# A change to a kernel

A Trainium2 kernel in Tile. Each change is traced through the code before it is run; then its result is given, and at the end why.

## The inputs

From the reference program:

~~~python
D_MODEL = 1024
BATCH = 1
SEQ = 256
DEPTH = 2
GRID_W = 64
CTX_LEN = 256
EPS = 1e-6
DEEPNORM_ALPHA = (2 * DEPTH) ** 0.25
DEEPNORM_BETA = (8 * DEPTH) ** -0.25
RET_HEADS = 8
RET_DK = 64
RET_DV = 128
RET_CHUNK = 128
RET_W = RET_HEADS * RET_DV
ATT_HEADS = 16
ATT_KV_HEADS = 4
ATT_DH = 64
ATT_W = ATT_HEADS * ATT_DH
Q_BLOCK = 128
ROPE_THETA = 10000.0
CONV_CH = 1024
CONV_K = 31
N_EXPERTS = 64
TOP_K = 8
N_GROUPS = 8
TOPK_GROUPS = 4
D_EXPERT = 256
D_SHARED = 256
ROUTED_SCALE = 2.5
MOE_BLOCK = 128
N_BRANCHES = 3
SPLIT_SIZES = (RET_HEADS * RET_DK, RET_HEADS * RET_DK, RET_W, RET_W,
               ATT_W, ATT_KV_HEADS * ATT_DH, ATT_KV_HEADS * ATT_DH,
               2 * CONV_CH, N_BRANCHES * D_MODEL)
D_IN = sum(SPLIT_SIZES)
kernel_name = 'hybrid_dit_retention_gqa_conformer_moe'
~~~

The reference program's inputs, by name, type and shape:

~~~text
x: float32 [1, 256, 1024]
c: float32 [1, 1024]
ctx: float32 [1, 256, 1024]
c_ctx: float32 [1024]
w_ada: float32 [2, 1024, 6144]
b_ada: float32 [2, 6144]
w_in: float32 [2, 1024, 9728]
ret_decay_logit: float32 [2, 2, 8]
att_q_norm: float32 [2, 64]
att_k_norm: float32 [2, 64]
conv_dw: float32 [2, 31, 1024]
conv_db: float32 [2, 1024]
conv_ln_g: float32 [2, 1024]
conv_ln_b: float32 [2, 1024]
w_ret_o: float32 [2, 1024, 1024]
w_att_o: float32 [2, 1024, 1024]
w_conv_o: float32 [2, 1024, 1024]
w_out: float32 [2, 1024, 1024]
ln1_g: float32 [2, 1024]
ln1_b: float32 [2, 1024]
w_router: float32 [2, 1024, 64]
router_bias: float32 [2, 64]
w_exp_gate: float32 [2, 64, 1024, 256]
w_exp_up: float32 [2, 64, 1024, 256]
w_exp_down: float32 [2, 64, 256, 1024]
w_sh_gate: float32 [2, 1024, 256]
w_sh_up: float32 [2, 1024, 256]
w_sh_down: float32 [2, 256, 1024]
ln2_g: float32 [2, 1024]
ln2_b: float32 [2, 1024]
~~~

## The kernel

This version passes the check below. Parts that the changes do not touch are left out, as marked.

~~~python
import numpy as np
from contextlib import ExitStack, contextmanager, nullcontext
import concourse.bass as bass
import concourse.tile as tile
from concourse import mybir
from concourse.bass import ds
from concourse.hw_specs import get_activation_tables
F32 = mybir.dt.float32
FR = mybir.dt.float32r
BF = mybir.dt.bfloat16
I32 = mybir.dt.int32
AF = mybir.ActivationFunctionType
OP = mybir.AluOpType
AX = mybir.AxisListType
PSUM = bass.MemoryType.PSUM
DRAM = bass.MemoryType.DRAM
D = 1024
T = 256
L = 2
EPS = 1e-6
ALPHA = (2 * L) ** 0.25
NE = 64
BIG = 3.0e38
LOWP = 300
GLOW = 300
EARLY = ((), (0,1,2,3))
QLOW = 350
POOL_CONV = {0: (), 1: ()}
MIX_WEIGHTS = {0: (0, 0), 1: (1, 1)}
SHARE = {'ret': (1, 2), 'merge': (0, 0), 'att': (2, 2), 'out': 0, 'ada': 1, 'shared': 0}
LN_EXP = list(get_activation_tables("")).index("natural_log_exp_and_others")
GROUPS = {0: ((0, 1), (2, 3)), 1: ((0,), (1,))}
CAPS = {0: [240, 204, 168, 164, 160, 152, 148, 144, 140, 128, 124, 120, 120, 116, 112, 112, 108, 104, 100, 100, 92, 92, 88,
# ... lines 34 to 38 left out
def spread(caps):
    kind = [(c > 64) + (c > 128) for c in caps]
    return sorted(range(NE), key=lambda s: ((kind[:s].count(kind[s]) + 0.5) / kind.count(kind[s]), s))
def blocks(cap):
    return [cap] if cap <= 128 else [128, cap - 128]
_C = {}
_off = 0
# ... lines 46 to 50 left out
NCONST = _off
S_RQ, S_RK, S_RV, S_RG, S_AQ, S_AK, S_AV, S_CU, S_GT = 0, 2, 4, 8, 12, 16, 17, 18, 26
def body(ctx, tc, A, out, dbg=None):
    nc = tc.nc
    pe, act, dve, pool, sp = nc.tensor, nc.scalar, nc.vector, nc.gpsimd, nc.sync
    def mkpool(name, bufs, space=None):
        kw = {} if space is None else {"space": space}
        return ctx.enter_context(tc.tile_pool(name=name, bufs=bufs, **kw))
    consts = mkpool("consts", 1)
# ... lines 60 to 62 left out
    def dump(name, ap):
        if dbg is not None and name in dbg:
            sp.dma_start(dbg[name], ap)
    nchunk = [0]
    def hilo(hi, lo, src, eng=dve):
        act.activation(hi, src, AF.Copy)
        eng.tensor_tensor(lo, src, hi, op=OP.subtract)
    WP, turns = [], {"raw": 0, "parts": 0}
    share = [0]
    @contextmanager
    def split_on_pool(every):
        share.append(share[0])
        share[0] = every
        yield
        share[0] = share.pop()
    @contextmanager
    def weight_pool(name, raw, parts, own=False):
        with tc.tile_pool(name=name, bufs=1, reuse_waits="tile") as p:
            WP.append(dict(pool=p, raw=raw, parts=parts, own=own))
            yield
            WP.pop()
    def buffer(kind):
        scopes = [w for w in WP if w["own"]] if kind == "raw" else []
        scopes = scopes or WP
        i = turns[kind] % sum(w[kind] for w in scopes)
        turns[kind] += 1
        for w in scopes:
            if i < w[kind]:
                return w["pool"], w[kind]
            i -= w[kind]
    def load(ap):
        p, n = buffer("raw")
        w = p.tile([128, 2048], F32, name="raw", tag="raw", bufs=n)
        sp.dma_start(w, ap)
        return w
    def piece(w, j, nk):
        p, n = buffer("parts")
        hi, lo = (p.tile([128, 1024], FR, name=z, tag=z, bufs=n) for z in ("whi", "wlo"))
        nchunk[0] += 1
        hilo(hi, lo, w[:, j * 1024:j * 1024 + 1024], pool if share[0] and nchunk[0] % share[0] == 0 else dve)
        return tuple(z.rearrange("p (k n) -> p k n", k=nk) for z in (hi, lo))
    def chunk(ap, nk):
        w = load(ap) if isinstance(ap, bass.AP) else ap
        return [piece(w, j, nk) for j in range(2)]
    def slab(ap):
        return chunk(ap, 4)
    def w_ada(l, j):
        return A["w_ada"][l * 24 + j]
    cv = consts.tile([128, 8, 2], F32, name="cv")
    sp.dma_start(cv, A["cond"].rearrange("p (k n) -> p k n", k=8))
    FIRST = (0, 4, 1, 5, 2, 6, 3, 7)
# ... lines 114 to 117 left out
    cst = consts.tile([128, NCONST], F32, name="cst")
    sp.dma_start(cst, A["consts"])
    def C(n, p=128):
        o, w = _C[n]
        return cst[:p, o:o + w]
    ident = C("ident")
    mean_d = consts.tile([128, 128], F32, name="mean_d")
    dve.memset(mean_d, 1.0 / D)
    mean_e = consts.tile([128, 128], F32, name="mean_e")
    dve.memset(mean_e, 1.0 / 128)
    ones_b = consts.tile([128, 128], BF, name="ones_b")
    dve.memset(ones_b, 1.0)
    upper_b = consts.tile([128, 128], BF, name="upper_b")
    dve.tensor_scalar(upper_b, C("iota"), C("eid"), None, op0=OP.is_gt)
    eps = consts.tile([128, 1], F32, name="eps")
# ... lines 133 to 135 left out
    def bank(tag="mm", bufs=4):
        return ps.tile([128, 512], F32, name=tag, tag=tag, bufs=bufs)
    def mm(o, a, b, start, stop):
        ops = []
        for x, y in zip(a, b):
            ops += [(x[0], y[0]), (x[0], y[1])]
            if len(x) == 2:
                ops.append((x[1], y[0]))
        for i, (l_, r_) in enumerate(ops):
            pe.matmul(o, l_, r_, start=start and i == 0, stop=stop and i == len(ops) - 1)
    def rsqrt_small(P, o, var, n):
        v, a = (P.tile(list(o.shape), F32, name=z, tag="rs_" + z, bufs=2) for z in ("v", "a"))
        dve.tensor_scalar(v, var, n, EPS, op0=OP.mult, op1=OP.add)
        dve.tensor_scalar(o.bitcast(I32), v.bitcast(I32), 1, None, op0=OP.logical_shift_right)
        dve.tensor_scalar(o.bitcast(I32), o.bitcast(I32), -1.0, 1597463007.0, op0=OP.mult, op1=OP.add)
        for _ in range(3):
            dve.tensor_tensor(a, o, o, op=OP.mult)
            dve.scalar_tensor_tensor(a, a, -0.5, v, op0=OP.mult, op1=OP.mult)
            dve.scalar_tensor_tensor(o, a, 1.5, o, op0=OP.add, op1=OP.mult)
    def ln_exp_set():
        tc.keep_in_program_order(act.add_instruction(mybir.InstLoadActFuncSet(
            name=nc.get_next_instruction_name(), engine=mybir.EngineType.Activation, act_func_set_id=LN_EXP, ins=[], outs=[])))
    def rsqrt(o, var, n):
        act.activation(o, var, AF.Ln, bias=eps[:o.shape[0]], scale=n)
        act.activation(o, o, AF.Exp, scale=-0.5)
    act.activation(cv, cv, AF.Silu)
    cv2 = consts.tile([128, 8, 4], FR, name="cv2")
    hilo(cv2[:, :, 0:2], cv2[:, :, 2:4], cv)
    cv4 = consts.tile([128, 8, 4], F32, name="cv4")
    dve.memset(cv4, 0.0)
    dve.tensor_copy(cv4[:, :, 0:2], cv)
    modrow = dr.tile([L, 6, 16, 128], F32, name="modrow")
    modT = consts.tile([128, L, 6, 8, 2], F32, name="modT")
    bT_ada = consts.tile([128, L, 6, 8], F32, name="bT_ada")
# ... lines 170 to 172 left out
    lnT = consts.tile([128, L * 4, 8], F32, name="lnT")
    sp.dma_start(lnT, A["lnT"].rearrange("p (i k) -> p i k", k=8))
    hb = consts.tile([128, 16, 512], FR, name="hb")
    def ada(l, chunks, loaded=(), split=True):
        def modulation(j, r):
            m, k0 = j // 4, 2 * (j % 4)
            q = bank("aux", 2)
            for i in range(2):
                pe.matmul(q[:, 2 * i:2 * i + 2], r[:, i * 128:i * 128 + 128], C("sel", 4), start=True, stop=True)
            dve.tensor_tensor(modT[:, l, m, k0:k0 + 2], q[:, :4].rearrange("p (a b) -> p a b", a=2),
                              bT_ada[:, l, m, k0:k0 + 2, None].to_broadcast([128, 2, 2]), op=OP.add)
            done[m] = done.get(m, 0) + 1
            if m > 1 and done[m] == 4:
                q = bank("aux", 2)
                pe.transpose(q[:16, :128], modT[:, l, m].rearrange("p k w -> p (k w)"), ident)
                s = wk.tile([16, 128], F32, name="adasum", tag="adasum")
                act.activation(s, q[:16, :128], AF.Copy)
                act.dma_start(modrow[l, m], s)
        done = {}
        last = None
        for i, j in enumerate(chunks):
            w = loaded[i] if i < len(loaded) else load(w_ada(l, j))
            p = bank()
            r = wk.tile([4, 256], F32, name="adarow", tag="adarow", bufs=4)
            if split:
                w = slab(w)
                for k in range(8):
                    wh, wl = (z[:, k % 4] for z in w[k // 4])
                    pe.matmul(p[:4, :256], cv2[:, k], wh, start=k == 0, stop=False)
                    pe.matmul(p[:2, :256], cv2[:, k, 0:2], wl, start=False, stop=k == 7)
            else:
                for k in range(8):
                    pe.matmul(p[:4, :256], cv4[:, k], w[:, k * 256:k * 256 + 256], start=k == 0, stop=k == 7)
            act.activation(r, p[:4, :256], AF.Copy)
            if last:
                modulation(*last)
            last = j, r
        modulation(*last)
    def bcast(P, ap, name, bufs=1):
        t = P.tile([128, D], F32, name=name, tag=name, bufs=bufs)
        sp.dma_start(t, ap.to_broadcast([128, D]))
        return t
    def mod_b(P, l, m, who, bufs=1):
        t = P.tile([128, D], F32, name=f"mod{m}", tag=f"mod{m}", bufs=bufs)
        ap = modrow[l:l + 1, m].rearrange("o (k w) c -> o w k c", w=2)[:, who]
        sp.dma_start(t.rearrange("p (k c) -> p k c", c=128), ap.to_broadcast([128, 8, 128]))
        return t
    lg = consts.tile([128, L * 16], F32, name="lg")
    sp.dma_start(lg, A["decay"].to_broadcast([128, L * 16]))
    e_, s_, s2, t_ = (consts.tile([128, L * 16], F32, name=n) for n in ("e_", "s_", "s2", "t_"))
# ... lines 223 to 235 left out
    lgx = consts.tile([128, 3, L * 8], F32, name="lgx")
# ... lines 237 to 241 left out
    h2d = dr.tile([512, D], F32, name="h2d")
    yd = dr.tile([512 + 128, D], F32, name="yd")
    gd = dr.tile([2, 8, 128, 512], F32, name="gd")
    xd = dr.tile([512, D], F32, name="xd")
    x1d = dr.tile([512, D], F32, name="x1d")
    def actt(name):
        return wk.tile([128, 512], F32, name=name, tag="act", bufs=3)
    def pool_of(name, side=None):
        return tc.tile_pool(name=name, bufs=1, reuse_waits="tile", side=side)
    def after_norm(l, m, ln):
        f = wk.tile([128, 2, 8, 2], F32, name="fuse", tag="fuse", bufs=1)
        g, b = (lnT[:, ln + i, :, None].to_broadcast([128, 8, 2]) for i in range(2))
        dve.tensor_tensor(f[:, 0], modT[:, l, m + 1], g, op=OP.mult)
        dve.tensor_tensor(f[:, 1], modT[:, l, m + 1], b, op=OP.mult)
        dve.tensor_tensor(f[:, 1], f[:, 1], modT[:, l, m], op=OP.add)
        return f[:, 0], f[:, 1]
    def enter(x, w, mod, hi, lo):
        for c in range(2):
            p = bank("tr", 2)
            h_ = actt("h_")
            for k in range(4):
                ks = slice(k * 128, k * 128 + 128)
                pe.transpose(p[:, ks], x[:, c * 512 + k * 128:c * 512 + k * 128 + 128], ident)
            for k in range(4):
                ks = slice(k * 128, k * 128 + 128)
                f, b = (z[:, 4 * c + k, w:w + 1] for z in mod)
                if k % 2:
                    dve.tensor_scalar(h_[:, ks], p[:, ks], f, b, op0=OP.mult, op1=OP.add)
                else:
                    act.activation(h_[:, ks], p[:, ks], AF.Identity, bias=b, scale=f)
            hilo(hi[:, 4 * c:4 * c + 4], lo[:, 4 * c:4 * c + 4], h_.rearrange("p (k n) -> p k n", k=4))
    def enter_mix(x, t, mod):
        ts = slice(t * 128, t * 128 + 128)
        enter(x, t // 2, mod, hb[:, 0:8, ts], hb[:, 8:16, ts])
    def row(name):
        return wk.tile([128, D], F32, name=name, tag="row", bufs=4)
    h4 = lambda z: z.rearrange("p a (h e) -> p a h e", e=64)
    def rope(P, o, src):
        nh = src.shape[2]
        c_ = cosT[:, :, None, :].to_broadcast([128, 2, nh, 32])
        s__ = sinT[:, :, None, :].to_broadcast([128, 2, nh, 32])
        x1, x2 = src[:, :, :, 0:32], src[:, :, :, 32:64]
        for o_, y1, y2, op in ((o[:, :, :, 0:32], c_, s__, OP.subtract), (o[:, :, :, 32:64], s__, c_, OP.add)):
            tmp = P.tile([128, 2, nh, 32], F32, name="rtmp", tag="rtmp", bufs=2)
            dve.tensor_tensor(o_, x1, y1, op=OP.mult)
            dve.tensor_tensor(tmp, x2, y2, op=OP.mult)
            dve.tensor_tensor(o_, o_, tmp, op=op)
    def mix(l):
        hT = [(hb[:, k], hb[:, 8 + k]) for k in range(8)]
        NQ = 512 if l == 0 else T
        NT = NQ // 128
        NS = NQ // T
        B2 = 1 if l == 0 else 2
        def wi(s):
            return slab(A["w_in"][l * 38 + s])
        def wo(i, s):
            return slab(A["w_o"][(l * 4 + i) * 4 + s])
        def projT(w, n):
            o = [bank(), bank()]
            for h in range(2):
                for c in range(2):
                    mm(o[c][:, :n], [tuple(z[:, k, c * 128:c * 128 + 128] for z in w[h]) for k in range(4)],
                       [tuple(z[:, :n] for z in hT[4 * h + k]) for k in range(4)], h == 0, h == 1)
            return o
        def proj(w, src, nt):
            o = [bank().rearrange("p (a b) -> p a b", a=2) for _ in range(nt // 2)]
            for t in range(nt):
                for h in range(2):
                    mm(o[t // 2][:, t % 2], [tuple(z[:, t * 128:t * 128 + 128] for z in src[4 * h + k]) for k in range(4)],
                       [tuple(z[:, k] for z in w[h]) for k in range(4)], h == 0, h == 1)
            return o
        merged, early = [], set()
        with pool_of(f"mix{l}") as M:
            def newT():
                return [tuple(M.tile([128, NQ], FR, name="bT", tag="bT", bufs=16) for _ in range(2)) for _ in range(8)]
            def gates(br, s, ahead=False):
                gate = projT(wi(S_GT + br * 4 + s), NQ)
                sg = []
                for i in range(2):
                    sg.append(actt("sg")[:, :NQ])
                    act.activation(sg[i], gate[i][:, :NQ], AF.Copy if ahead else AF.Sigmoid)
                    if ahead:
                        act.dma_start(gd[br, 2 * s + i, :, :NQ], sg[i])
                        early.add((br, s))
                return sg
# ... lines 327 to 376 left out
    def norm(x_):
        st = wk.tile([128, 2, 6], F32, name="bst", tag="bst")
        mv, v, y, a = (wk.tile([128, n], F32, name=z, tag=z) for z, n in (("mv", 2), ("nv", 1), ("ny", 1), ("na", 1)))
        for i in range(2):
            dve.bn_stats(st[:, i], x_[:, i * 512:i * 512 + 512])
        dve.bn_aggr(mv, st)
        dve.tensor_scalar(v, mv[:, 1:2], EPS, None, op0=OP.add)
        dve.tensor_scalar(y.bitcast(I32), v.bitcast(I32), 1, None, op0=OP.logical_shift_right)
        dve.tensor_scalar(y.bitcast(I32), y.bitcast(I32), -1.0, 1597463007.0, op0=OP.mult, op1=OP.add)
        for three in (3.0, 12.0, 768.0):
            dve.scalar_tensor_tensor(a, y, y, v, op0=OP.mult, op1=OP.mult)
            dve.scalar_tensor_tensor(y, a, -three, y, op0=OP.add, op1=OP.mult)
        dve.tensor_scalar(y, y, -1.0 / 8192, None, op0=OP.mult)
        dve.tensor_scalar(x_, x_, mv[:, 0:1], y, op0=OP.subtract, op1=OP.mult)
    def conv(l, P, NQ, NS, proj_t, newT):
        cpk = P.tile([128, 8, 34], F32, name="cpk")
# ... lines 393 to 395 left out
        def conv_tile(t):
# ... lines 397 to 400 left out
            G = P.tile([128, NS, T + 30], F32, name="G", tag="G", bufs=2)
# ... lines 402 to 404 left out
            y = P.tile([128, NQ], F32, name="cy", tag="cy", bufs=8)
# ... lines 406 to 410 left out
        def conv_norm():
# ... lines 412 to 420 left out
            rs = P.tile([128, NQ], F32, name="crs")
# ... lines 422 to 426 left out
        def conv_out(bT):
            for t in range(8):
                hilo(bT[t][0], bT[t][1], ys[t])
            return bT
        return conv_tile, conv_norm, conv_out
    def retention(l, P, NQ, NS, NT, B2, proj_r, proj_t, bT):
        delta = C("delta").rearrange("p (j i) -> p j i", j=2)
        def two(name, dt=F32):
            return P.tile([128, 2, T], dt, name=name, tag=name, bufs=2)
# ... lines 436 to 452 left out
        for half in range(2):
            qT, kT = [], []
            for s0, nt, dst in ((S_RQ, NT, qT), (S_RK, 4, kT)):
# ... lines 456 to 460 left out
                for pr in range(2):
# ... lines 462 to 464 left out
                    hi = P.tile([128, nt * 128], FR, name="rqk", tag=f"rqk{s0}", bufs=4)
                    lo = P.tile([128, nt * 128], FR, name="rqk", tag=f"rqk{s0}", bufs=4)
                    hilo(hi[:, :nt * 128], lo[:, :nt * 128], p[:, :nt * 128])
                    dst.append((hi, lo))
            for pr in range(2):
                vb = proj_r(S_RV + half * 2 + pr, 4)
                vh, vl = (wk.tile([128, 4, 256], FR, name=n, tag="row", bufs=4) for n in ("vh", "vl"))
# ... lines 472 to 475 left out
                for hh in range(2):
                    rgs.append(P.tile([128, NQ], F32, name="rg", tag="rg", bufs=2))
                    act.activation(rgs[hh], gt[hh][:, :NQ], AF.Silu)
                ln_exp_set()
                for hh in range(2):
# ... lines 481 to 502 left out
                    y = P.tile([128, NQ], F32, name="ry", tag="ry", bufs=2)
# ... lines 504 to 517 left out
    def attention(l, P, NQ, NS, NT, B2, proj_r, bT):
        nrm = P.tile([128, 2, 64], F32, name="nrm")
        sp.dma_start(nrm.rearrange("p a e -> p (a e)"), A["qk_norm"][l:l + 1].to_broadcast([128, 128]))
        dve.tensor_scalar(nrm[:, 0], nrm[:, 0], 0.125, None, op0=OP.mult)
        def heads(s, nt, which):
            bs = [h4(b) for b in proj_r(s, nt)]
            nb = len(bs)
            z = P.tile([128, 4, 256], F32, name="z", tag="z", bufs=2)
            zn = P.tile([128, 512], F32, name="P", tag="P", bufs=4).rearrange("p (a n) -> p a n", a=2)
            ss, rr = (P.tile([128, 2, 2, 4], F32, name=n, tag=n, bufs=2) for n in ("ss", "rr"))
# ... lines 528 to 538 left out
        def turned(z, pr, nt, n, tag, bufs):
            p = bank("tr", 2)
            for t in range(nt):
                pe.transpose(p[:, t * 128:t * 128 + 128], z[:, t, pr * 128:pr * 128 + 128], ident)
            hi = P.tile([128, n], FR, name=tag, tag=tag, bufs=bufs)
            lo = P.tile([128, n], FR, name=tag, tag=tag, bufs=bufs)
            hilo(hi, lo, p[:, :n])
            return hi, lo
# ... lines 547 to 549 left out
        vh = P.tile([128, 4, 256], FR, name="avh")
        vl = P.tile([128, 4, 256], FR, name="avl")
        for i in range(2):
            hilo(vh[:, 2 * i:2 * i + 2], vl[:, 2 * i:2 * i + 2], vb[i])
        def queries(s):
            z = heads(S_AQ + s, NT, 0)
            return [turned(z, pr, NT, NQ, "aqT", 8) for pr in range(2)]
        qT = {0: queries(0)}
        for s in range(4):
            g = s // 2
            for pr in range(2):
# ... lines 561 to 567 left out
                for w in range(NS):
# ... lines 569 to 571 left out
                    for hh in range(2):
                        o = 64 * hh
                        pth = P.tile([128, 4, T], FR, name="pth", tag="pth", bufs=2)
                        ptl = P.tile([128, 4, T], FR, name="ptl", tag="ptl", bufs=2)
                        for qt in range(2):
# ... lines 577 to 580 left out
                            st = P.tile([128, 2], F32, name="st", tag="st", bufs=4)
                            dve.tensor_reduce(st[:, 0:1], s_p, axis=AX.X, op=OP.max, negate=True)
                            pr_ = P.tile([128, 512], F32, name="P", tag="P", bufs=4)[:, :nk * 128]
# ... lines 584 to 587 left out
                            for j in range(nk):
                                pe.transpose(tp[:, j * 128:j * 128 + 128], pr_[:, j * 128:j * 128 + 128], ident)
                            hilo(pth[:, :nk, qt * 128:qt * 128 + 128], ptl[:, :nk, qt * 128:qt * 128 + 128],
                                 tp[:, :nk * 128].rearrange("p (j q) -> p j q", q=128))
                        vs = slice(g * 128, g * 128 + 128)
                        mm(ob[:, hh], [(vh[:, k0 + k, vs], vl[:, k0 + k, vs]) for k in range(nk)],
                           [(pth[:, k], ptl[:, k]) for k in range(nk)], True, True)
                    for hh in range(2):
                        o = 64 * hh
                        qs = slice(w * T, w * T + T)
                        hilo(dst[0][o:o + 64, qs], dst[1][o:o + 64, qs], ob[o:o + 64, hh])
    def moe(l, merged, x_src):
        NT = 4 if l == 0 else 2
        NQ = NT * 128
        NS = NT // 2
        caps = CAPS[l]
        seq = spread(caps)
        with pool_of(f"moe{l}") as K, ExitStack() as es:
            def keep(name, shape, dt=F32):
                return K.tile(shape, dt, name=name)
# ... lines 608 to 611 left out
            tokens = es.enter_context(ExitStack())
            S = tokens.enter_context(pool_of(f"tokens{l}", "right"))
            routing = es.enter_context(ExitStack())
            R = routing.enter_context(pool_of(f"route{l}"))
            def rt(name, shape, dt=F32):
                return R.tile(shape, dt, name=name)
            mT = [(hb[:, k, :NQ], hb[:, 8 + k, :NQ]) for k in range(8)]
            for k in range(8):
                hilo(mT[k][0], mT[k][1], merged[k])
            mod = after_norm(l, 3, 4 * l)
            gb, bb = bcast(R, A["ln"][l, 0:1], "lng"), bcast(R, A["ln"][l, 1:2], "lnb")
            wr = actt("wr")
            sp.dma_start(wr, A["w_router"][l])
            w2 = rt("w2", [128, 8, 128], FR)
            hilo(w2[:, :, 0:64], w2[:, :, 64:128], wr.rearrange("p (k n) -> p k n", k=8))
            rb = rt("rb", [128, 64])
            sp.dma_start(rb, A["router_bias"][l:l + 1].to_broadcast([128, 64]))
            h2T = [[S.tile([128, 8, 128], FR, name=f"h2T{t}{z}") for z in range(2)] for t in range(NT)]
            sc, sel, m, gate = (rt(n, [128, NT, 64]) for n in ("sc", "sel", "m", "gate"))
            mb = rt("mb", [128, NT, 64], BF)
            gateT = rt("gateT", [64, NQ])
            def choose(t):
                lgp = bank("aux", 2)
                for k in range(8):
                    pe.matmul(lgp[:, 0:128], h2T[t][0][:, k], w2[:, k], start=k == 0, stop=False)
                    pe.matmul(lgp[:, 0:64], h2T[t][1][:, k], w2[:, k, 0:64], start=False, stop=k == 7)
                lg2 = R.tile([128, 64], F32, name="lg2", tag="lg2", bufs=2)
                act.activation(lg2, lgp[:, 64:128], AF.Copy)
                dve.tensor_tensor(sc[:, t], lgp[:, 0:64], lg2, op=OP.add)
                act.activation(sc[:, t], sc[:, t], AF.Sigmoid)
                dve.tensor_tensor(sel[:, t], sc[:, t], rb, op=OP.add)
                top, gs, gt, gm, et, gsum = (R.tile([128, n], F32, name=z, tag=z, bufs=2) for z, n in (
                    ("top", 64), ("gs", 8), ("gt", 8), ("gm", 8), ("et", 8), ("gsum", 1)))
                top = top.rearrange("p (g e) -> p g e", e=8)
                for g in range(8):
                    dve.max(top[:, g], sel[:, t, g * 8:g * 8 + 8])
                dve.tensor_tensor(gs, top[:, :, 0], top[:, :, 1], op=OP.add)
                dve.max(gt, gs)
                dve.memset(gt[:, 4:8], BIG)
                dve.match_replace(gm, gt, gs, -BIG)
                dve.tensor_scalar(gm, gm, -BIG, None, op0=OP.is_equal)
                kept = gm[:, :, None].to_broadcast([128, 8, 8])
                sel8 = sel[:, t].rearrange("p (g e) -> p g e", e=8)
                dve.tensor_tensor(sel8, sel8, kept, op=OP.mult)
                dve.tensor_scalar(gm, gm, 1.0, BIG, op0=OP.subtract, op1=OP.mult)
                dve.tensor_tensor(sel8, sel8, kept, op=OP.add)
                dve.max(et, sel[:, t])
                dve.match_replace(m[:, t], et, sel[:, t], BIG)
                dve.tensor_tensor(m[:, t], m[:, t], sel[:, t], op=OP.not_equal)
                dve.tensor_copy(mb[:, t], m[:, t])
                dve.tensor_tensor(gate[:, t], sc[:, t], m[:, t], op=OP.mult)
                dve.tensor_reduce(gsum, gate[:, t], axis=AX.X, op=OP.add)
                dve.reciprocal(gsum, gsum)
                dve.tensor_scalar(gate[:, t], gate[:, t], 2.5, gsum, op0=OP.mult, op1=OP.mult)
                p = bank("tr", 2)
                pe.transpose(p[:64, :128], gate[:, t], ident)
                act.activation(gateT[:, t * 128:t * 128 + 128], p[:64, :128], AF.Copy)
            def project(g):
                o = {t: [bank(), bank()] for t in g}
                def part(t, s, w):
                    for h in range(2):
                        mm(o[t][s // 2][:, s % 2 * 256:s % 2 * 256 + 256],
                           [tuple(z[:, t * 128:t * 128 + 128] for z in mT[4 * h + k]) for k in range(4)],
                           [tuple(z[:, k] for z in w[h]) for k in range(4)], h == 0, h == 1)
                for s in range(4):
                    w = slab(A["w_o"][(l * 4 + 3) * 4 + s])
                    for t in g:
                        part(t, s, w)
                return o
            with split_on_pool(SHARE["out"]):
                xr = {}
                for g in GROUPS[l]:
                    w = g[0] // 2
                    g2 = mod_b(R, l, 2, w)
                    for t in g:
                        xr[t] = row("xr")
                        sp.dma_start(xr[t], x_src[t * 128:t * 128 + 128])
                    o = project(g)
                    for t in g:
                        x = xr[t]
                        for c in range(2):
                            cs = slice(c * 512, c * 512 + 512)
                            y = actt("yo")
                            dve.tensor_tensor(y, o[t][c], g2[:, cs], op=OP.mult)
                            dve.scalar_tensor_tensor(x[:, cs], x[:, cs], ALPHA, y, op0=OP.mult, op1=OP.add)
                        norm(x)
                        enter(x, w, mod, h2T[t][0], h2T[t][1])
                        choose(t)
            tiles = lambda z: z[:, :NT * 64].rearrange("p (t e) -> p t e", t=NT)
            cp = bank("aux", 2)
            for t in range(NT):
# ... lines 703 to 712 left out
            ep = bank("aux", 2)
            pe.matmul(ep[0:1, 0:64], C("eid", 64), perm, start=True, stop=True)
            dve.tensor_copy(eid, ep[0:1, 0:64])
            pp = bank("aux", 2)
            for t in range(NT):
                for u in range(t + 1):
                    pe.matmul(pp[:, t * 64:t * 64 + 64], upper_b if u == t else ones_b, mb[:, u], start=u == 0, stop=u == t)
            posm, posT = rt("posm", [128, NT, 64]), rt("posT", [64, NQ])
            dve.scalar_tensor_tensor(posm, tiles(pp), 1.0, m, op0=OP.add, op1=OP.mult)
            dve.tensor_scalar(posm, posm, 1.0, None, op0=OP.subtract)
            p = bank("tr", 2)
# ... lines 724 to 731 left out
            pool.tensor_copy(vals[:, :, :, 0], C("tok")[:, :NT, None].to_broadcast([128, NT, 64]))
            pool.memset(vals[:, :, :, 1:2], 1.0)
            pool.tensor_copy(vals[:, :, :, 2], gts)
            dve.tensor_tensor(over, pos, C(f"caps{l}")[:, None, :].to_broadcast([128, NT, 64]), op=OP.is_ge)
            ov = rt("ov", [128, 1])
            dve.tensor_reduce(ov, over, axis=AX.XY, op=OP.add)
            op_ = bank("aux", 2)
            pe.matmul(op_[:, 0:1], mean_e, ov, start=True, stop=True)
            dve.tensor_scalar(ovi, op_[:, 0:1], 128.0, None, op0=OP.mult)
            dve.tensor_tensor(over, over, gts, op=OP.mult)
            def weights(src, j):
                return chunk(src[:, j * 2048:j * 2048 + 2048], 2)
            def halves_gu(w, h, o, xh):
                for i in range(2):
                    mm(o, [xh(4 * h + 2 * i + k) for k in range(2)], [tuple(z[:, k] for z in w[i]) for k in range(2)],
                       h == 0 and i == 0, h == 1 and i == 1)
            def swiglu(o, b, n):
                sg = K.tile([128, 256], F32, name="sgl", tag="sgl", bufs=2)
                act.activation(sg[:n], b[:n, 0:256], AF.Silu)
                dve.tensor_tensor(o[:n], b[:n, 256:512], sg[:n], op=OP.mult)
            def hidden_T(hid, n):
                p = bank("tr", 2)
                for f in range(2):
                    pe.transpose(p[:, f * n:f * n + n], hid[:n, f * 128:f * 128 + 128], ident[:n, :n])
                return p[:, :2 * n].rearrange("p (f n) -> p f n", f=2)
            def hid_tiles():
                return [K.tile([128, 2, 128], FR, name="hid2", tag="hid2", bufs=4) for _ in range(2)]
            def dense(src, hx, use, tiles=range(NT)):
                bks = {t: bank() for t in tiles}
                for h in range(2):
                    w = weights(src, h)
                    for t in tiles:
                        halves_gu(w, h, bks[t], lambda k: hx(t, k))
                sh = {}
                for t in tiles:
                    hid = K.tile([128, 256], F32, name="hid", tag="hid", bufs=2)
                    swiglu(hid, bks[t], 128)
                    hh, hl = hid_tiles()
                    hilo(hh, hl, hidden_T(hid, 128))
                    sh[t] = hh, hl
                w = weights(src, 2)
                for c in range(2):
                    for t in tiles:
                        o = bank()
                        mm(o, [tuple(z[:, f] for z in sh[t]) for f in range(2)],
                           [tuple(z[:, f] for z in w[c]) for f in range(2)], True, True)
                        use(t, c, o)
            def blk(s):
                return blocks(caps[seq[s]])
            GN = 8
            pend, ohs, tabs = [], {}, {}
            def one_hot(s):
                ohs[s] = []
                for b, n in enumerate(blk(s)):
                    oh = K.tile([128, NT, 128], F32, name="oh", tag="oh", bufs=2)[:, :, :n]
                    dve.scalar_tensor_tensor(oh, C("iota")[:, None, :n].to_broadcast([128, NT, n]), b * 128.0,
                                             pos[:, :, seq[s]:seq[s] + 1].to_broadcast([128, NT, n]),
                                             op0=OP.add, op1=OP.is_equal)
                    ohs[s].append(oh)
            def table(s, flush=False):
                for oh, n in zip(ohs.pop(s), blk(s)):
                    if not pend:
                        pend.append(bank("aux", 2))
                        dve.memset(pend[0][:, :3 * (GN + 1)], 0.0)
                    j = len(pend) - 1
                    for t in range(NT):
                        pe.matmul(pend[0][:n, j * 3:j * 3 + 3], oh[:, t], vals[:, t, seq[s]], start=t == 0, stop=t == NT - 1)
                    pend.append(s)
                if len(pend) <= GN and s < 63 and not flush:
                    return
                m = len(pend) - 1
                tab = K.tile([128, GN + 1, 3], F32, name="tab", tag="tab", bufs=6)
                act.activation(tab[:, :m], pend[0][:, :3 * m].rearrange("p (s c) -> p s c", c=3), AF.Copy)
                ix = K.tile([128, GN + 1, 2], I32, name="ix", tag="ix", bufs=6)
                fx = K.tile([128, GN + 1], F32, name="fx", tag="fx", bufs=2)
                dve.tensor_copy(ix[:, :m, 0], tab[:, :m, 0])
                dve.tensor_scalar(fx[:, :m], tab[:, :m, 1], -1.0, C("dummy"), op0=OP.add, op1=OP.mult)
                dve.tensor_tensor(ix[:, :m, 1], tab[:, :m, 0], fx[:, :m], op=OP.subtract)
                for j, e in enumerate(pend[1:]):
                    tabs.setdefault(e, []).append((tab[:, j], ix[:, j]))
                pend.clear()
            for s in range(GN + 2):
                one_hot(s)
                table(s, s in (1, 3))
            for t in range(NT):
                if t % 2 == 0:
                    m4, m3 = (mod_b(R, l, m, t // 2) for m in (4, 3))
                dve.tensor_tensor(xr[t], xr[t], gb, op=OP.mult)
                pool.tensor_tensor(xr[t], xr[t], bb, op=OP.add)
                act.dma_start(x1d[t * 128:t * 128 + 128], xr[t])
                h_ = R.tile([128, D], F32, name="h2", tag="h2", bufs=2)
                dve.tensor_tensor(h_, xr[t], m4, op=OP.mult)
                pool.tensor_tensor(h_, h_, m3, op=OP.add)
                act.dma_start(h2d[t * 128:t * 128 + 128], h_)
            routing.close()
            ysh = {}
            def put(t, c, o):
                if c == 0:
                    ysh[t] = row("ysh")
                act.activation(ysh[t][:, c * 512:c * 512 + 512], o, AF.Copy)
                if c == 1:
                    act.dma_start(yd[t * 128:t * 128 + 128], ysh[t])
            if l == 0:
                ada(1, FIRST, (), False)
            for g in GROUPS[0] if l == 0 else (range(NT),):
                dense(A["w_shared"][l], lambda t, k: tuple(z[:, k] for z in h2T[t]), put, g)
            es.enter_context(weight_pool(f"w_moe{l}", 5, 0, True))
            turns["raw"] = 0
            xhs, os_, hids, shs = {}, {}, {}, {}
            regs = {}
            order = []
            for s in range(65):
                order += [(s, 0), (s, 1)] if s < 64 else []
                order += [(s - 1, 2)] if s else []
            index = {c: i for i, c in enumerate(order)}
            raws, parts = [], []
            def ahead(n_raw, n_parts):
                while len(raws) < min(n_raw, len(order)):
                    s, j = order[len(raws)]
                    if s not in regs:
                        regs[s] = sp.value_load(eid[0:1, seq[s]:seq[s] + 1], min_val=0, max_val=63)
                    src = A["w_exp"][ds(regs[s] + l * 64, 1)].rearrange("o p n -> p (o n)")
                    raws.append(load(src[:, j * 2048:j * 2048 + 2048]))
                while len(parts) < min(n_parts, 256):
                    q = len(parts)
                    c = index[q // 4, q % 4 // 2]
                    ahead(c + 1, 0)
                    parts.append(piece(raws[c], q % 2, 2))
            LP, LR = 3, 6
            ahead(5, 0)
            tokens.close()
            es.enter_context(weight_pool(f"p_moe{l}", 0, 1))
            es.enter_context(weight_pool(f"x_moe{l}", 2, 0, True))
            es.enter_context(split_on_pool(4))
            E = es.enter_context(pool_of(f"slots{l}"))
            xgs = []
            for i in range(2):
                w = WP[0]["pool"].tile([128, 2048], F32, name="raw", tag="raw", bufs=WP[0]["raw"])
                pool.memset(w, 0.0)
                xgs += [w[:, :D], w[:, D:]]
            for i in range(2):
                xgs.append(E.tile([128, D], F32, name=f"xg{i}"))
                pool.memset(xgs[-1], 0.0)
            turn, nslot = [0], [0]
            def fetch(ix, rows_):
                xg = xgs[turn[0] % len(xgs)]
                turn[0] += 1
                pool.indirect_dma_start(out=xg[:rows_], out_offset=None, in_=h2d[:],
                                        in_offset=bass.IndirectOffsetOnAxis(ap=ix[:rows_, 0:1], axis=0))
                return xg
            def slot():
                nslot[0] += 1
                return hb[:, nslot[0] % 16].rearrange("p (k n) -> p k n", k=4)
            def turned(xg, rows_):
                n = 64 if rows_ <= 64 else rows_
                xt = [slot() for _ in range(2 if n == 64 else 4)]
                for c in range(2):
                    p = bank("tr", 2)
# ... lines 890 to 900 left out
            def take(s, i):
                q = 4 * s + i
                ahead(index[s, i // 2] + LR, q + LP + 1)
                return parts[q]
            def start(s):
                if s >= 64:
                    return
                xhs[s] = [fetch(tabs[s][b][1], n) for b, n in enumerate(blk(s))]
            def finish_in(s):
                if s < 64:
                    xhs[s] = [turned(xg, n) for xg, n in zip(xhs[s], blk(s))]
            def gate_up(s, i):
                if s >= 64:
                    return
                if i == 0:
                    os_[s] = [bank() for _ in blk(s)]
                w = take(s, i)
                for b, n in enumerate(blk(s)):
                    xh = xhs[s][b]
                    mm(os_[s][b][:128 if n <= 64 else n], [xh(2 * i + k) for k in range(2)],
                       [tuple(z[:, k] for z in w) for k in range(2)], i == 0, i == 3)
            def activate(s):
# ... lines 923 to 925 left out
                for b, n in enumerate(blk(s)):
                    o = os_[s][b]
                    hid = E.tile([128, 256], F32, name="hidp", tag="hidp", bufs=3)
# ... lines 929 to 936 left out
            def turn_hidden(s):
                if s < 0:
                    return
                shs[s] = []
                for hid, n in zip(hids[s], blk(s)):
                    n = max(n, 64)
                    hT_ = E.tile([128, 2, 128], F32, name="hT_", tag="hT_", bufs=4)
                    act.activation(hT_[:, :, :n], hidden_T(hid, n), AF.Copy)
                    shs[s].append(hT_)
            def down(s):
                if s < 0:
                    return
                ys = [row("y") for _ in blk(s)]
                ahead(index[s, 2] + 1, 0)
                w = raws[index[s, 2]].rearrange("p (c f n) -> p c f n", c=2, f=2)
                for c in range(2):
                    cs = slice(c * 512, c * 512 + 512)
                    for b, n in enumerate(blk(s)):
                        m = max(n, 64)
                        yo = bank()
                        for f in range(2):
                            pe.matmul(yo[:m], shs[s][b][:, f, :m], w[:, c, f], start=f == 0, stop=f == 1)
                        act.activation(ys[b][:n, cs], yo[:n], AF.Copy, scale=tabs[s][b][0][:n, 2:3])
                for b, n in enumerate(blk(s)):
                    pool.indirect_dma_start(out=yd[:], in_=ys[b][:n], in_offset=None, compute_op=OP.add,
                                            out_offset=bass.IndirectOffsetOnAxis(ap=tabs[s][b][1][:n, 1:2], axis=0))
            def general():
# ... lines 964 to 977 left out
                with tc.For_i(0, 64, 1) as s:
                    e = sp.value_load(eid[0:1, ds(s, 1)], min_val=0, max_val=63)
                    gcol = K.tile([128, 4], F32, name="gcol", tag="gcol", bufs=2)
                    dve.tensor_copy(gcol[:, :NT], over[:, :, ds(s, 1)].rearrange("p t o -> p (t o)"))
                    def add(t, c, o):
                        cs = slice(c * 512, c * 512 + 512)
                        dve.scalar_tensor_tensor(acc[t][:, cs], o, gcol[:, t:t + 1], acc[t][:, cs],
                                                 op0=OP.mult, op1=OP.add)
# ... lines 986 to 1017 left out
            with pool_of(f"post{l}") as P:
# ... lines 1019 to 1025 left out
                for t in range(NT):
                    if t % 2 == 0:
                        g5 = mod_b(P, l, 5, t // 2, 2)
                    f = P.tile([128, D], F32, name="f", tag="f", bufs=4)
# ... lines 1030 to 1039 left out
    rows = []
# ... lines 1041 to 1046 left out
    with pool_of("start") as P:
        z = P.tile([128, D], F32, name="z0")
# ... lines 1049 to 1055 left out
def constants():
    c = np.zeros((128, NCONST), np.float32)
    def put(n, v):
        o, w = _C[n]
        c[:, o:o + w] = v
# ... lines 1061 to 1085 left out
    def slabs(w):
        l, d, n = w.shape
        return w.reshape(l, 8, 128, n // 256, 256).transpose(0, 3, 2, 1, 4).reshape(l * (n // 256), 128, 2048)
# ... lines 1089 to 1110 left out
    def ffn(wg, wu, wd):
        n = wg.shape[0]
        gu = np.concatenate([wg, wu], -1).reshape(n, 8, 128, 512).transpose(0, 2, 1, 3).reshape(n, 128, 4096)
        return np.concatenate([gu, wd.reshape(n, 2, 128, 2, 512).transpose(0, 2, 3, 1, 4).reshape(n, 128, 2048)], 2)
# ... lines 1115 to 1117 left out
def kernel(**inputs):
    import concourse.bacc as bacc
    from concourse.bass_utils import run_bass_kernel_spmd
    a = pack(inputs)
    nc = bacc.Bacc("TRN2", target_bir_lowering=False, num_devices=1)
    A = {k: nc.dram_tensor(f"in_{k}", v.shape, mybir.dt.from_np(v.dtype), kind="ExternalInput").ap() for k, v in a.items()}
    out = nc.dram_tensor("out_0", (T, D), F32, kind="ExternalOutput").ap()
    with tile.TileContext(nc) as tc, ExitStack() as ctx:
        body(ctx, tc, A, out)
    r = run_bass_kernel_spmd(nc, [{f"in_{k}": v for k, v in a.items()}], core_ids=[0])
    return np.asarray(r.results[0]["out_0"]).reshape(1, T, D)
~~~

## The check

Each version is built for the chip and then run in the instruction-level simulator with its race detector on. The run must end, and the outputs must be finite and agree with the reference within bounds. A version can fail by a data race, a semaphore race, a deadlock, NaN or inf, wrong values, a read of memory that it has not written, or a refusal by the build. The simulator fills memory that was never written with NaN and refuses most reads of bytes that still belong to an earlier tile. Tile gives a tile its slot at its first write; tiles of one tag take their slots in the order in which the code first writes them, while other ready work may be reordered; a deadlock over slots is found when the kernel is built.

## Change 1, to the kernel above

~~~diff
--- before.py
+++ after.py
@@ -29,7 +29,6 @@
 MIX_WEIGHTS = {0: (0, 0), 1: (1, 1)}
 SHARE = {'ret': (1, 2), 'merge': (0, 0), 'att': (2, 2), 'out': 0, 'ada': 1, 'shared': 0}
 LN_EXP = list(get_activation_tables("")).index("natural_log_exp_and_others")
-GROUPS = {0: ((0, 1), (2, 3)), 1: ((0,), (1,))}
 CAPS = {0: [240, 204, 168, 164, 160, 152, 148, 144, 140, 128, 124, 120, 120, 116, 112, 112, 108, 104, 100, 100, 92, 92, 88,
             88, 88, 88, 80, 76, 64, 64, 64, 64, 64, 64, 64, 64, 64, 64, 60, 60, 56, 56, 56, 48, 48, 48, 48, 48, 44, 44,
             44, 44, 40, 40, 36, 36, 36, 32, 32, 32, 28, 28, 28, 20],
@@ -609,24 +608,22 @@
             pos, gts, over = (keep(n, [128, NT, 64]) for n in ("pos", "gts", "over"))
             vals = keep("vals", [128, NT, 64, 3])
             ovi = keep("ovi", [128, 1], I32)
-            tokens = es.enter_context(ExitStack())
-            S = tokens.enter_context(pool_of(f"tokens{l}", "right"))
             routing = es.enter_context(ExitStack())
             R = routing.enter_context(pool_of(f"route{l}"))
+            routing.enter_context(weight_pool(f"w_out{l}", 0, 5))
             def rt(name, shape, dt=F32):
                 return R.tile(shape, dt, name=name)
             mT = [(hb[:, k, :NQ], hb[:, 8 + k, :NQ]) for k in range(8)]
             for k in range(8):
                 hilo(mT[k][0], mT[k][1], merged[k])
             mod = after_norm(l, 3, 4 * l)
-            gb, bb = bcast(R, A["ln"][l, 0:1], "lng"), bcast(R, A["ln"][l, 1:2], "lnb")
             wr = actt("wr")
             sp.dma_start(wr, A["w_router"][l])
             w2 = rt("w2", [128, 8, 128], FR)
             hilo(w2[:, :, 0:64], w2[:, :, 64:128], wr.rearrange("p (k n) -> p k n", k=8))
             rb = rt("rb", [128, 64])
             sp.dma_start(rb, A["router_bias"][l:l + 1].to_broadcast([128, 64]))
-            h2T = [[S.tile([128, 8, 128], FR, name=f"h2T{t}{z}") for z in range(2)] for t in range(NT)]
+            h2T = [[hb[:, 8 * z:8 * z + 8, t * 128:t * 128 + 128] for z in range(2)] for t in range(NT)]
             sc, sel, m, gate = (rt(n, [128, NT, 64]) for n in ("sc", "sel", "m", "gate"))
             mb = rt("mb", [128, NT, 64], BF)
             gateT = rt("gateT", [64, NQ])
@@ -666,37 +663,28 @@
                 p = bank("tr", 2)
                 pe.transpose(p[:64, :128], gate[:, t], ident)
                 act.activation(gateT[:, t * 128:t * 128 + 128], p[:64, :128], AF.Copy)
-            def project(g):
-                o = {t: [bank(), bank()] for t in g}
-                def part(t, s, w):
-                    for h in range(2):
-                        mm(o[t][s // 2][:, s % 2 * 256:s % 2 * 256 + 256],
-                           [tuple(z[:, t * 128:t * 128 + 128] for z in mT[4 * h + k]) for k in range(4)],
-                           [tuple(z[:, k] for z in w[h]) for k in range(4)], h == 0, h == 1)
-                for s in range(4):
-                    w = slab(A["w_o"][(l * 4 + 3) * 4 + s])
-                    for t in g:
-                        part(t, s, w)
-                return o
+            xr = {}
             with split_on_pool(SHARE["out"]):
-                xr = {}
-                for g in GROUPS[l]:
-                    w = g[0] // 2
-                    g2 = mod_b(R, l, 2, w)
-                    for t in g:
-                        xr[t] = row("xr")
-                        sp.dma_start(xr[t], x_src[t * 128:t * 128 + 128])
-                    o = project(g)
-                    for t in g:
-                        x = xr[t]
-                        for c in range(2):
-                            cs = slice(c * 512, c * 512 + 512)
-                            y = actt("yo")
-                            dve.tensor_tensor(y, o[t][c], g2[:, cs], op=OP.mult)
-                            dve.scalar_tensor_tensor(x[:, cs], x[:, cs], ALPHA, y, op0=OP.mult, op1=OP.add)
-                        norm(x)
-                        enter(x, w, mod, h2T[t][0], h2T[t][1])
-                        choose(t)
+                w = [slab(A["w_o"][(l * 4 + 3) * 4 + s]) for s in range(4)]
+                for t in range(NT):
+                    if t % 2 == 0:
+                        g2 = mod_b(R, l, 2, t // 2)
+                    x = xr[t] = row("xr")
+                    sp.dma_start(x, x_src[t * 128:t * 128 + 128])
+                    o = [bank(), bank()]
+                    for s in range(4):
+                        for h in range(2):
+                            mm(o[s // 2][:, s % 2 * 256:s % 2 * 256 + 256],
+                               [tuple(z[:, t * 128:t * 128 + 128] for z in mT[4 * h + k]) for k in range(4)],
+                               [tuple(z[:, k] for z in w[s][h]) for k in range(4)], h == 0, h == 1)
+                    for c in range(2):
+                        cs = slice(c * 512, c * 512 + 512)
+                        y = actt("yo")
+                        dve.tensor_tensor(y, o[c], g2[:, cs], op=OP.mult)
+                        dve.scalar_tensor_tensor(x[:, cs], x[:, cs], ALPHA, y, op0=OP.mult, op1=OP.add)
+                    norm(x)
+                    enter(x, t // 2, mod, h2T[t][0], h2T[t][1])
+                    choose(t)
             tiles = lambda z: z[:, :NT * 64].rearrange("p (t e) -> p t e", t=NT)
             cp = bank("aux", 2)
             for t in range(NT):
@@ -756,26 +744,28 @@
                 return p[:, :2 * n].rearrange("p (f n) -> p f n", f=2)
             def hid_tiles():
                 return [K.tile([128, 2, 128], FR, name="hid2", tag="hid2", bufs=4) for _ in range(2)]
-            def dense(src, hx, use, tiles=range(NT)):
-                bks = {t: bank() for t in tiles}
-                for h in range(2):
-                    w = weights(src, h)
-                    for t in tiles:
-                        halves_gu(w, h, bks[t], lambda k: hx(t, k))
-                sh = {}
-                for t in tiles:
-                    hid = K.tile([128, 256], F32, name="hid", tag="hid", bufs=2)
-                    swiglu(hid, bks[t], 128)
-                    hh, hl = hid_tiles()
-                    hilo(hh, hl, hidden_T(hid, 128))
-                    sh[t] = hh, hl
-                w = weights(src, 2)
-                for c in range(2):
-                    for t in tiles:
+            def dense(src, hx, use, tiles, stream=False):
+                def down(t):
+                    for c in range(2):
                         o = bank()
                         mm(o, [tuple(z[:, f] for z in sh[t]) for f in range(2)],
-                           [tuple(z[:, f] for z in w[c]) for f in range(2)], True, True)
+                           [tuple(z[:, f] for z in w[2][c]) for f in range(2)], True, True)
                         use(t, c, o)
+                w, sh = [weights(src, j) for j in range(3 if stream else 2)], {}
+                for t in tiles:
+                    o = bank()
+                    for h in range(2):
+                        halves_gu(w[h], h, o, lambda k: hx(t, k))
+                    hid = K.tile([128, 256], F32, name="hid", tag="hid", bufs=2)
+                    swiglu(hid, o, 128)
+                    sh[t] = hid_tiles()
+                    hilo(*sh[t], hidden_T(hid, 128))
+                    if stream:
+                        down(t)
+                if not stream:
+                    w.append(weights(src, 2))
+                    for t in tiles:
+                        down(t)
             def blk(s):
                 return blocks(caps[seq[s]])
             GN = 8
@@ -810,20 +800,21 @@
                 for j, e in enumerate(pend[1:]):
                     tabs.setdefault(e, []).append((tab[:, j], ix[:, j]))
                 pend.clear()
-            for s in range(GN + 2):
+            for s in range(4):
                 one_hot(s)
                 table(s, s in (1, 3))
-            for t in range(NT):
-                if t % 2 == 0:
-                    m4, m3 = (mod_b(R, l, m, t // 2) for m in (4, 3))
-                dve.tensor_tensor(xr[t], xr[t], gb, op=OP.mult)
-                pool.tensor_tensor(xr[t], xr[t], bb, op=OP.add)
-                act.dma_start(x1d[t * 128:t * 128 + 128], xr[t])
-                h_ = R.tile([128, D], F32, name="h2", tag="h2", bufs=2)
-                dve.tensor_tensor(h_, xr[t], m4, op=OP.mult)
-                pool.tensor_tensor(h_, h_, m3, op=OP.add)
-                act.dma_start(h2d[t * 128:t * 128 + 128], h_)
-            routing.close()
+            with pool_of(f"rows{l}") as Y:
+                gb, bb = bcast(Y, A["ln"][l, 0:1], "lng"), bcast(Y, A["ln"][l, 1:2], "lnb")
+                for t in range(NT):
+                    if t % 2 == 0:
+                        m4, m3 = (mod_b(Y, l, m, t // 2) for m in (4, 3))
+                    dve.tensor_tensor(xr[t], xr[t], gb, op=OP.mult)
+                    pool.tensor_tensor(xr[t], xr[t], bb, op=OP.add)
+                    act.dma_start(x1d[t * 128:t * 128 + 128], xr[t])
+                    h_ = Y.tile([128, D], F32, name="h2")
+                    dve.tensor_tensor(h_, xr[t], m4, op=OP.mult)
+                    pool.tensor_tensor(h_, h_, m3, op=OP.add)
+                    act.dma_start(h2d[t * 128:t * 128 + 128], h_)
             ysh = {}
             def put(t, c, o):
                 if c == 0:
@@ -833,8 +824,11 @@
                     act.dma_start(yd[t * 128:t * 128 + 128], ysh[t])
             if l == 0:
                 ada(1, FIRST, (), False)
-            for g in GROUPS[0] if l == 0 else (range(NT),):
-                dense(A["w_shared"][l], lambda t, k: tuple(z[:, k] for z in h2T[t]), put, g)
+            dense(A["w_shared"][l], lambda t, k: tuple(z[:, k] for z in h2T[t]), put, range(NT), True)
+            for s in range(4, GN + 2):
+                one_hot(s)
+                table(s)
+            routing.close()
             es.enter_context(weight_pool(f"w_moe{l}", 5, 0, True))
             turns["raw"] = 0
             xhs, os_, hids, shs = {}, {}, {}, {}
@@ -859,7 +853,6 @@
                     parts.append(piece(raws[c], q % 2, 2))
             LP, LR = 3, 6
             ahead(5, 0)
-            tokens.close()
             es.enter_context(weight_pool(f"p_moe{l}", 0, 1))
             es.enter_context(weight_pool(f"x_moe{l}", 2, 0, True))
             es.enter_context(split_on_pool(4))
~~~

### Trace

1. The diff in order.
 - `GROUPS` is removed.
 - `tokens`/`S` are removed, and `weight_pool(f"w_out{l}", 0, 5)` is entered on `routing`.
 - `lng`/`lnb` leave R.
 - `h2T` becomes slices of `hb` instead of tiles of S.
 - `project` is removed. Four slabs are made first, then one loop runs over t.
 - `dense` takes `tiles` without a default and a `stream` flag.
 - Tables 0..3 are made early and 4..9 after the shared expert.
 - The LayerNorm rows move to a pool Y, with `h2` in one buffer.
 - `routing.close()` comes after `dense`, and `tokens.close()` goes.

2. Removed names. Does a printed line still use `GROUPS`, `tokens`, `S` or `project`? The uses in the projection loop and the `dense` call are both replaced, and no other printed line names them. `general` is partly left out, so its call of `dense` is not visible. A three-argument call would now be a TypeError. The old default meant `range(NT)`, and at l=0 that makes eight `hid2` tiles with `bufs=4`, all read only after the last is written. The passing code could not have built such a call for layer 0, so any layer-0 call there must pass its tiles. The rest is unseen.

3. Aliasing in `hb`. `h2T[t][z] = hb[:, 8*z:8*z+8, t*128:...]` lies on top of `mT[k] = (hb[:, k], hb[:, 8+k])`. Does `enter` overwrite merged data that is still needed? At t=0 the matmuls for s=0..3 read only `z[:, 0:128]`, all of them written in the code before `enter` writes columns 0..127. At t=1 the columns are 128..255, untouched by t=0. At t=3 they are 384..511, the last block. For l=1, NQ=256 and t=0,1 use disjoint halves likewise. Both views are of one tile, so Tile records the write-after-read from `enter` to the matmuls of t. The old grouped order, with two tiles per slab, is gone, and each t reads its block completely before replacing it.

4. Shapes of the aliased views. `enter` writes `hi[:, 4*c:4*c+4]`, which is [128,4,128], from `h_` rearranged to the same. This is the form that `enter_mix` gives with `hb[:, 0:8, ts]`. `choose` reads `h2T[t][0][:, k]`, [128,128], FR, as the stationary operand against `w2`, also FR. Partitions come from dim 0 and the free step is unit, so the operands are legal.

5. How long must `hb` stay intact? The readers are `choose` and `dense`. Later writers such as the `slot()` tiles in `turned` follow `dense` in the code and write the same tile, so they are ordered after it. `ada(1, ...)` between them uses `cv4` and raw weights only. The gathered slots overwrite nothing still wanted.

6. Eight weight pieces live at once. `w = [slab(...) for s in range(4)]` writes 4 × 2 = 8 pieces before the first matmul. Are there eight slots? The base scope's size is on a left-out line, but the expert phase hints at it. `take(s, i)` calls `ahead(..., q + LP + 1)` with LP=3, so pieces q..q+3 are written before piece q is read, and the visible addition there is `p_moe` with 1. With fewer than four slots, piece q+3 would wait for piece q, whose reader comes later. The passing kernel therefore likely has at least 3 in the base, and 3 + 5 = 8. The rotation is `turns["parts"] % 8`, and eight consecutive turns hit each residue once: three in the base pool and five in `w_out`, whatever the starting turn. No slot is asked for twice within the eight. If the base is larger there is slack.

7. Raw buffers. `w_out` adds 0 raw, so `if i < w[kind]` skips it. Four loads rotate through the base raw slots, and each is released by its two pieces, which are written before the next load. The `sp` queue then carries `g2` and `xr`. At t=2 the reload of `mod2` waits for the DVE reads of t=1, which depend on nothing later on `sp`. The wait chain points backward only.

8. Row slots and PSUM. `xr[0..3]` fills the four `row` slots at l=0, as before, and `ysh` is first written after the Y loop has read them. In the projection, `o = [bank(), bank()]` takes two of four `mm` banks per t. Within a bank, s=0 finishes with stop before s=1's start clears the bank's bits. The PSUM page of the Trainium skill says that only bits are cleared, not data, so the finished left half survives, and `dve` reads both halves afterwards.

9. `dense` with `stream=True`. `weights(src, j)` for j=0..2 gives 6 live pieces in at least 8 slots. For t=0, `o` gets h=0, i=0 with start and h=1, i=1 with stop. `hid`, two `hid2` tiles and `down(0)` with two banks follow. t=1 takes the other two `hid2` tiles, and t=2 takes those of t=0, whose readers in `down(0)` precede it. `w[2][c]` is a piece with k=2, so `z[:, f]` is [128,512]. `down` is local to `dense` and closes over `w` and `sh`, both bound before the call. With `stream` false there are four pieces, then two more: four slots suffice, since `w[0]` and `w[1]` have been read by then.

10. Tables. `table(3, True)` flushes and `pend.clear()` runs, so no `aux` bank is held through Y, `ada` and `dense`. `range(4, GN + 2)` resumes with s=4 and reads `pos` and `vals`, both in K, and constants. The order 0..9 and the flush points are unchanged, so `tab`/`ix` have the same sequence.

11. Pool nesting. Y is opened and closed inside `routing`. `routing.close()` leaves `w_out` first, popping the last WP entry, which is `w_out` since `w_moe` is entered afterwards, then R. `gb`, `bb`, `m4`, `m3` are loaded in Y before use. `h2` in one buffer makes the write for t+1 wait for the DMA of t on `act`, which nothing later holds back.

12. Space at l=0. Removed: S 32 KiB and, from R, `lng`, `lnb`, `mod4`, `mod3`, two `h2`, 24 KiB. Added: `w_out` 5 × 8 = 40 KiB, and Y 5 × 4 = 20 KiB. The net is +4 KiB at the Y peak. At l=1 S was only 16 KiB, so the net there is +20 KiB, but `sc`, `posm` and the like halve. The full total cannot be formed from the printed lines. In the later expert phase S no longer sits beside `w_moe`, so that point shrinks.

13. Weighing. No printed line gives a race, a cycle, an unwritten read or a wrong index. The riskiest new access is `enter` writing `hb` over `mT`. It is closed by the t loop, whose matmuls read only `t * 128:t * 128 + 128` before `enter(x, t // 2, mod, h2T[t][0], h2T[t][1])`. What remains possible is a build refusal for space, or at an unseen `dense` call. The forecast is a pass.

Verdict before the run: it passes the check (chance of passing: 83 in 100).

### Result

The version passed the check.

## Why change 1 passed

A near version deadlocked:

~~~text
DeadlockException: Deadlock detected!
Tile whi_8374 (needed by I-8376, InstActivation from kernel.py::67) is waiting for a slot of tag 'whi' (without tag= or offset=, a tile's tag is its name) of pool 'w_out0' (bufs=5); all of that tag's slots are held by whi_7714, whi_7718, whi_7724, whi_7728, whi_7748.
Tile raw_8403 (needed by I-8404, InstDMACopy from kernel.py::95) is waiting for a slot of tag 'raw' (without tag= or offset=, a tile's tag is its name) of pool 'weights' (bufs=2); all of that tag's slots are held by raw_8372, raw_8399.
If the tiles on a line above must be live at the same time, raise bufs= for their tag or give some of them another tag.
[cut]
~~~

From that version to this one:

~~~diff
--- before.py
+++ after.py
@@ -686,7 +686,4 @@
                     enter(x, t // 2, mod, h2T[t][0], h2T[t][1])
                     choose(t)
-                    if l == 0 and t > 1:
-                        with split_on_pool(1):
-                            ada(1, FIRST[4 * t - 8:4 * t - 4])
             tiles = lambda z: z[:, :NT * 64].rearrange("p (t e) -> p t e", t=NT)
             cp = bank("aux", 2)
@@ -804,5 +801,5 @@
                     tabs.setdefault(e, []).append((tab[:, j], ix[:, j]))
                 pend.clear()
-            for s in range(GN + 2):
+            for s in range(4):
                 one_hot(s)
                 table(s, s in (1, 3))
@@ -826,5 +823,10 @@
                 if c == 1:
                     act.dma_start(yd[t * 128:t * 128 + 128], ysh[t])
+            if l == 0:
+                ada(1, FIRST, (), False)
             dense(A["w_shared"][l], lambda t, k: tuple(z[:, k] for z in h2T[t]), put, range(NT), True)
+            for s in range(4, GN + 2):
+                one_hot(s)
+                table(s)
             routing.close()
             es.enter_context(weight_pool(f"w_moe{l}", 5, 0, True))
~~~

The tightest place is the piece pool. `w = [slab(A["w_o"][(l * 4 + 3) * 4 + s]) for s in range(4)]` makes 4 × 2 = 8 pieces, and every t reads all of them, so none is free before the last t. `weight_pool(f"w_out{l}", 0, 5)` adds five slots. A piece requested inside the t loop before the last trip would, if there is no ninth slot, have to wait for readers in a later trip.

The near version requested exactly that: `ada(1, FIRST[4 * t - 8:4 * t - 4])` at t=2 (the call at t=3 comes after the last reads), with `split` at its default, so `slab(w)` makes pieces. The message shows `whi_8374` waiting on `w_out0`, whose five slots are held by five earlier `whi` tiles, likely `w_o` pieces. Their last matmuls, at t=3, stand behind that `ada` in code order; likely the `mm` bank order keeps them there, since the message is cut. `raw_8403` waiting on two full `raw` slots is likely the knock-on.

This version calls `ada(1, FIRST, (), False)` after the loop. With `False` it multiplies raw weights by `cv4` and takes no piece. The rule is the stated one of the check: tiles of one tag get slots in the code's order of first writes.

The aliased `h2T` is safe: trip t reads only block t of `mT` before `enter` replaces it.

On a chip. No chip run of this version is shown, and a pass in the simulator leaves that open.

The trace in hindsight. Step 6 decided it, with the remark in step 5 that `ada` "uses `cv4` and raw weights only". The rest of the trace closes the aliasing, banks and rows correctly. Step 6 inferred at least three base slots from `LP` because the base scope's line is left out; the pass fits that, and the message confirms the five of `w_out0` and two base `raw` slots, not the base piece count. Step 2's doubt about a call of `dense` in `general` and step 12's unformed space total are settled by the pass as far as the build goes.

To carry over. When a change keeps a list of tiles live across a loop, count the slots of their tag and, if none is spare, check that nothing inside the loop requests another tile of that tag before the last trip's reads.
